# A change to a kernel

A Trainium2 kernel in raw Bass. Each change is traced through the code before it is run; then its result is given, and at the end why.

## The inputs

From the reference program:

~~~python
D_MODEL = 1024
BATCH = 1
SEQ = 256
DEPTH = 2
CHUNK = 64
N_META = 16
SB_HEADS = 8
SB_HEAD_DIM = 64
SB_WIDTH = SB_HEADS * SB_HEAD_DIM
CONV_CH = D_MODEL // 2
CONV_K = 31
D_FF = 2816
Q_BLOCK = 128
NORM_EPS = 1e-6
LN_EPS = 1e-5
IN_SIZES = [SB_WIDTH, SB_WIDTH, SB_WIDTH, CONV_CH, CONV_CH, D_MODEL, D_MODEL]
IN_SPLITS = [int(s) for s in np.cumsum(IN_SIZES)[:-1]]
IN_WIDTH = int(sum(IN_SIZES))
N_MIXERS = 4
RMS_EPS = 1e-6
D_FF_2 = ((8 * D_MODEL // 3 + 255) // 256) * 256
DA_HEAD_DIM = 64
DA_HEADS = D_MODEL // (2 * DA_HEAD_DIM)
DA_QBLOCK = 128
RT_HEADS = 4
RT_KEY_DIM = D_MODEL // RT_HEADS
RT_VAL_DIM = 2 * RT_KEY_DIM
RT_CHUNK = 128
SG_WIDTH = 3 * D_MODEL
SG_GROUPS = 8
SG_CHUNK = 128
LRU_WIDTH = ((4 * D_MODEL // 3 + 255) // 256) * 256
LRU_BLOCK = 128
LRU_BLOCKS = LRU_WIDTH // LRU_BLOCK
CONV_WIDTH = 4
RG_C = 8.0
_drawn_inputs = setup_inputs
def setup_inputs(seed=0):
    out = dict(first_inputs(seed))
    for name, value in second_inputs(seed + 1).items():
        if name != "x":
            out[name + "_2"] = value
    return out
def setup_inputs(seed=0):
    import zlib
    import numpy as np
    out = dict(_drawn_inputs(seed))
    spreads = {}
    factors = {'ffn1_norm_2': 3.791,
     'ffn2_norm_2': 5.923,
     'da_q_gain_2': 4.668,
     'da_k_gain_2': 5.247,
     'da_subln_2': 10.688,
     'rt_subln_2': 58.0}
    for name, (base, spread) in spreads.items():
        noise = np.random.default_rng([zlib.crc32(name.encode()), seed]).standard_normal(out[name].shape)
        drawn = base * np.exp(spread * noise) if base else spread * noise
        out[name] = __import__('jax').numpy.asarray(drawn.astype(out[name].dtype))
    for name, factor in factors.items():
        out[name] = (out[name] * factor).astype(out[name].dtype)
    return out
~~~

## The kernel

This version passes the check below. Parts that the changes do not touch are left out, as marked.

~~~python
import math
from contextlib import ExitStack
import numpy as np
import concourse.bass as bass
from concourse import mybir
D = 1024
KD = D // 128
META = 16
SEQ = 256
T = META + SEQ
FF = 2816
FT = FF // 128
HALF = FT // 2
K8 = KD * 128
K11 = HALF * 128
RING = 4
X_PARTS = 4
X_TILES = KD // X_PARTS
CONV_K = 31
CH = 4
SB_HEADS = 8
DA_HEADS = 8
# ... lines 23 to 27 left out
FINAL = PHASES.index("final")
LAST_MIX = FINAL - 2
STREAM = {
    "ffn": [(2 * FT, K8), (2 * KD, K11)],
    "mix": [(36, K8), (8, K8), (8, K8)],
    "da": [(24, K8), (8, K8)],
# ... lines 34 to 40 stand in the diff
        out.append(dict(P=p, P8=p8, P11=p11, A=a, F=f))
        for count, cols in STREAM[kind]:
            p += count
            if cols == K8:
                p8 += count
# ... lines 46 to 64 left out
PLACE = [*(t for c in CONV_ORDER for t in (12 + c, 16 + c)), *range(8, 12), *QK_PLACE, *range(28, 36), *range(20, 28)]
FIRST_PANELS = 16
IN_PANELS = 36
A_SLOT, B_SLOT, V_SLOT, Q_SLOT, K_SLOT, G_SLOT = 12, 16, 8, 0, 4, 20
# ... lines 69 to 71 left out
    both = [t for pair in zip(b, a[lead:]) for t in pair]
# ... lines 73 to 79 left out
MIX_BANKS = 3
V_BANKS = (6, 7, 5)
TAP_BANK = 3
FOUR_BANKS = 4 * RT_HEADS + 8
TAP_RING = 4
# ... lines 85 to 93 stand in the diff
    ALU = mybir.AluOpType
    ACT = mybir.ActivationFunctionType
    AX = mybir.AxisListType
    ctx = ExitStack()
    with ctx:
        def sb(name, shape, dt=f32, where=None):
            return (where or ctx).enter_context(nc.sbuf_tensor(name, shape, dt))
        def sem(name):
            return ctx.enter_context(nc.semaphore(name))
        raw = sb("raw", [128, RING, K11])
        whi = sb("whi", [128, RING, K11], f32r)
        wlo = sb("wlo", [128, RING, K11], f32r)
        h = sb("h", [128, KD, T])
        u_hi = sb("u_hi", [128, KD, T], f32r)
        u_lo = sb("u_lo", [128, KD, T], f32r)
        sq = sb("sq", [128, T])
        ssq = sb("ssq", [128, T])
        R = sb("R", [128, T])
        epsilons = sb("epsilons", [128, 3])
        rms_eps, ln_eps, one = (epsilons[:, i:i + 1] for i in range(3))
        consts = sb("consts", [128, CONSTS, 128])
        mean_d, mean_512, mean_128, mean_64, ident, ones_f, tri_f = (consts[:, i, :] for i in range(7))
# ... lines 116 to 160 left out
        with ExitStack() as area:
            dist = sb("dist", [128, 384], f32, area)
            dist_r = sb("dist_r", [128, 384], f32r, area)
            slope_r = sb("slope_r", [128, DA_HEADS, 128], f32r, area)
            dqk = sb("dqk", [128, 2, 2, SEQ], f32, area)
            dsq = sb("dsq", [128, 2, SEQ], f32, area)
            drq = sb("drq", [128, 2, SEQ], f32, area)
# ... lines 168 to 176 stand in the diff
            da_ = sb("da_", [128, 384], f32, area)
            dT_hi = sb("dT_hi", [128, 2, 384], f32r, area)
# ... lines 179 to 183 left out
            dy_hi = sb("dy_hi", [128, DA_HEADS, SEQ], f32r, area)
            dy_lo = sb("dy_lo", [128, DA_HEADS, SEQ], f32r, area)
# ... lines 186 to 206 left out
        bank = [ctx.enter_context(nc.psum_tensor(f"bank{i}", [128, 512], f32)) for i in range(6)]
# ... lines 208 to 210 left out
        raw_loaded = [sem(f"raw_loaded{i}") for i in range(RING)]
        hi_ready, lo_ready, panel_used = sem("hi_ready"), sem("lo_ready"), sem("panel_used")
        a_evac = sem("a_evac")
        h_done, u_hi_ready, u_ready = sem("h_done"), sem("u_hi_ready"), sem("u_ready")
# ... lines 215 to 232 left out
        m_hi_ready, m_ready, gate_done = (sem(s) for s in ("m_hi_ready", "m_ready", "gate_done"))
        r2_log, d_ro_log, d_rq_log, r_ro_log = (
            sem(s) for s in ("r2_log", "d_ro_log", "d_rq_log", "r_ro_log"))
        qk_hi_ready, qk_ready, vt_full, v_hi_ready, v_ready = (
            sem(s) for s in ("qk_hi_ready", "qk_ready", "vt_full", "v_hi_ready", "v_ready"))
        z_full, az_done, e_done, l_done, nlk_done = (
            sem(s) for s in ("z_full", "az_done", "e_done", "l_done", "nlk_done"))
        lk_hi_ready, lk_ready, c_full = (sem(s) for s in ("lk_hi_ready", "lk_ready", "c_full"))
        at_hi_ready, at_ready = (sem(s) for s in ("at_hi_ready", "at_ready"))
# ... lines 242 to 249 stand in the diff
            sem(s) for s in ("d_t_full", "d_T_hi", "d_T_ready", "d_av_full", "d_o_done", "d_osq"))
        d_osum, d_ro_done, d_on_done, d_y_hi, d_y_ready = (
            sem(s) for s in ("d_osum", "d_ro_done", "d_on_done", "d_y_hi", "d_y_ready"))
        r_vt_full, r_v_hi, r_v_ready, r_qk_hi, r_qk_ready, r_s_full = (
            sem(s) for s in ("r_vt_full", "r_v_hi", "r_v_ready", "r_qk_hi", "r_qk_ready", "r_s_full"))
        r_dec, r_at_done, r_at_hi, r_at_ready, r_av_full, r_o_done = (
            sem(s) for s in ("r_dec", "r_at_done", "r_at_hi", "r_at_ready", "r_av_full", "r_o_done"))
        r_osq, r_osum, r_ro_done, r_on_done = (sem(s) for s in ("r_osq", "r_osum", "r_ro_done", "r_on_done"))
# ... lines 258 to 265 left out
        def products(pe, out, slot, k, x_hi, x_lo, first, last):
            w_h, w_l = whi[:, slot, k * 128:k * 128 + 128], wlo[:, slot, k * 128:k * 128 + 128]
            pe.matmul(out, w_h, x_hi, start=first, stop=False)
            pe.matmul(out, w_h, x_lo, start=False, stop=False)
            return pe.matmul(out, w_l, x_hi, start=False, stop=last)
        def act_split(act, n, it=0):
            if not isinstance(it, int) or n < PANELS:
                act.wait_ge(raw_loaded[n % RING], 16 * (n // RING + 1) + 16 * it)
                if n >= RING:
                    act.wait_ge(panel_used, n - RING + 1 + RING * it)
                act.activation(whi[:, n % RING, 0:COLS[n]], raw[:, n % RING, 0:COLS[n]],
                               ACT.Copy).then_inc(hi_ready, 1)
        def dve_split(dve, n, it=0):
            if not isinstance(it, int) or n < PANELS:
                dve.wait_ge(hi_ready, n + 1 + RING * it)
                dve.tensor_tensor(wlo[:, n % RING, 0:COLS[n]], raw[:, n % RING, 0:COLS[n]],
                                  whi[:, n % RING, 0:COLS[n]], ALU.subtract).then_inc(lo_ready, 1)
# ... lines 283 to 309 left out
        def pool_update(pool, y):
# ... lines 311 to 317 left out
            for f in range(KD):
# ... lines 319 to 323 left out
                else:
                    pool.wait_ge(ssq_done, KD * n + f)
                    pool.tensor_tensor(sq[:, win(y)], h[:, f, win(y)], h[:, f, win(y)],
                                       ALU.mult).then_inc(sq_done, 1)
                    pool.wait_ge(sq_done, (KD - 1) * (n - 1) + f)
                    pool.tensor_tensor(ssq[:, win(y)], ssq[:, win(y)], sq[:, win(y)],
                                       ALU.add).then_inc(ssq_done, 1)
                    if y == FINAL:
                        pool.wait_ge(gsq_done, f + 1)
                        if f > 1:
                            pool.wait_ge(gssq_done, f - 1)
# ... lines 335 to 341 stand in the diff
            return 0 if t <= RT_HEADS else 1
        def panel_bank(j):
# ... lines 344 to 369 left out
        def act_rsqrt(act, out, src, eps, log_done, count, done):
            act.activation(out, src, ACT.Ln, bias=eps).then_inc(log_done, 1)
            act.wait_ge(log_done, count)
            act.activation(out, out, ACT.Exp, scale=-0.5).then_inc(done, 1)
# ... lines 374 to 409 left out
        def _(pe):
# ... lines 411 to 436 left out
            def out_proj(y, n0, per_tile, tiles, x, ready, count, N, lag=3):
                group = RING // per_tile
                with pe.Fori(0, KD // group) as it:
                    for j in range(group):
                        pe.wait_ge(h_done, KD * (y + 1) + j - 1 + group * it)
                        for q in range(per_tile):
                            n = n0 + per_tile * j + q
                            pe.wait_ge(lo_ready, n + 1 + RING * it)
                            for k in range(tiles):
                                K, last = q * tiles + k, per_tile * tiles - 1
                                if j == 0 and (K == 0 or K > last - lag):
                                    pe.wait_ge(ready, count - (lag if K == 0 else last - K))
                                mm = products(pe, bank[4 + j % 2][:, 0:N], n % RING, k, *x(K),
                                              K == 0, K == last)
                            mm.then_inc(panel_used, 1)
            def mix(y, l):
                b = BASE[y]
                P, A = b["P"], b["A"]
# ... lines 455 to 486 left out
                def transpose_v():
                    pe.wait_ge(const_loaded, CONST_LOADS * 16)
                    pe.wait_ge(a_evac, A + 12)
                    vf = proj[:, :, :].rearrange("p a t -> p (a t)")
                    for bk, s0 in zip(V_BANKS, KEY_AT):
                        for f in range(4):
                            at = (V_SLOT + f) * T + s0
                            mm = pe.transpose(bank[bk][:, f * 128:f * 128 + 128], vf[:, at:at + 128], ident)
                        mm.then_inc(vt_full, 1)
# ... lines 496 to 541 left out
                for part in range(2):
                    for p in range(4):
# ... lines 544 to 548 left out
                        for ff in range(2):
                            g = 36 + 8 * part + 2 * p + ff
                            pe.wait_ge(a_evac, A + g - MIX_BANKS + 1)
                            for k in range(4):
# ... lines 553 to 556 left out
                                mm = products(pe, bank[g % MIX_BANKS][:, 0:N2], n % RING, 4 * ff + k, x_hi,
# ... lines 558 to 561 left out
            def in_panel2(y, j, acc=None):
                b = BASE[y]
                acc = j if acc is None else acc
                pe.wait_ge(lo_ready, b["P"] + j + 1)
                pe.wait_ge(a_evac, b["A"] + acc - (1 if acc < FOUR_BANKS + 2 else 3))
                for k in range(KD):
                    if j == 0 and k in (0, KD - 2, KD - 1):
                        pe.wait_ge(u_ready, u_base(y) + (KD - 2 if k == 0 else k + 1))
                    mm = products(pe, bank[panel_bank(acc)][:, 0:SEQ], (b["P"] + j) % RING, k, u_hi[:, k, META:T],
                                  u_lo[:, k, META:T], k == 0, k == KD - 1)
                mm.then_inc(panel_used, 1)
            def da(y):
# ... lines 574 to 580 stand in the diff
                        if k0 == 0:
                            pe.wait_ge(lo_ready, n + 1)
                        for k in range(k0, k1):
                            first = f % 2 == 0 and k == 0
                            w_h, w_l = (w[:, n % RING, k * 128:k * 128 + 128] for w in (whi, wlo))
                            for i, (w, x) in enumerate(((w_h, dy_hi), (w_h, dy_lo), (w_l, dy_hi))):
                                mm = pe.matmul(bank[f // 2][:, SEQ * (f % 2):SEQ * (f % 2) + SEQ], w, x[:, k, :],
                                               start=(first and i == 0), stop=(k == KD - 1 and i == 2),
                                               skip_group_check=True)
                        if k1 == KD:
                            mm.then_inc(panel_used, 1)
# ... lines 592 to 594 left out
                              start=True, stop=True).then_inc(d_qksum, 1)
                def scores(hd):
# ... lines 597 to 602 stand in the diff
                        for n, (qq, kk) in enumerate(((dn_hi, dn_hi), (dn_hi, dn_lo), (dn_lo, dn_hi))):
                            for m in range(2):
                                rows = slice(64 * m, 64 * m + 64)
                                pe.matmul(bank[6 + m][:, c0:c0 + w],
                                          qq[rows, 0, 128 * i:128 * i + 128], kk[rows, 1, 0:w],
                                          start=(i == 0 and n == 0), stop=False, skip_group_check=True)
                    for m in range(2):
                        mm = pe.matmul(bank[6 + m][:, 0:384], slope_r[:, hd, :], dist_r[:, :],
                                       start=False, stop=True, skip_group_check=True)
                    mm.then_inc(d_s_full, 1)
                def transpose_a(hd):
                    pe.wait_ge(d_a_done, 2 * (hd + 1))
                    if hd >= 1:
                        pe.wait_ge(d_T_ready, hd)
# ... lines 617 to 703 stand in the diff
                def v_panel(hd, q):
                    n = b["P"] + 8 * hd + 4 + q
                    pe.wait_ge(lo_ready, n + 1)
                    if q == 0 and hd >= 1:
                        pe.wait_ge(r_v_ready, 2 * hd)
                    for kk in range(2):
                        k = 2 * q + kk
                        w_h, w_l = (w[:, n % RING, 512 * kk:512 * kk + 512] for w in (whi, wlo))
                        for i in range(2):
                            tok = slice(META + 128 * i, META + 128 * i + 128)
                            pe.matmul(bank[2 + i][:, :], u_hi[:, k, tok], w_h, start=(k == 0), stop=False)
                            pe.matmul(bank[2 + i][:, :], u_lo[:, k, tok], w_h, start=False, stop=False)
                            mm = pe.matmul(bank[2 + i][:, :], u_hi[:, k, tok], w_l, start=False, stop=(k == KD - 1))
# ... lines 717 to 719 left out
                for t in range(RT_HEADS + 2):
                    for c in range(8):
# ... lines 722 to 727 left out
                        if t == 0 and c == 1:
                            for i in range(2):
                                mm = pe.matmul(bank[6][:, 2 * i:2 * i + 2], ssq[:, META + 128 * i:META + 128 * i + 128],
# ... lines 731 to 784 left out
        def _(act):
# ... lines 786 to 793 left out
            act_split(act, 1)
            act_split(act, 2)
            for f in range(KD):
                act.activation(x_square(f), h[:, f, :], ACT.Square).then_inc(x_sq_done, 1)
                if f == 3:
                    act_split(act, 3)
# ... lines 800 to 809 stand in the diff
                    for q in range(per_tile):
                        act_split(act, n0 + per_tile * f + q + RING)
            def ffn(y):
                b, W = BASE[y], win(y)
# ... lines 814 to 841 left out
            def mix(y, l):
                b = BASE[y]
                P, A, H = b["P"], b["A"], SB_HEADS * l
# ... lines 845 to 861 left out
                def panel(j):
                    act_split(act, P + j + RING)
                    if 12 <= j < 20:
                        f = (j - 12) // 2
                        act.wait_ge(a_evac, A + j + 1)
                        act.activation(qk[:, f if j % 2 else 8 + f, :], proj[:, PLACE[j], :],
                                       ACT.Copy).then_inc(qk_hi_ready, 1)
# ... lines 869 to 888 left out
                for t in range(SB_HEADS + 3):
# ... lines 890 to 940 left out
                    if t == NORM_HEAD + 1:
                        for c in range(CH):
                            act.wait_ge(yn_done, CH * l + c + 1)
                            act.activation(proj[:, A_SLOT + c, W2], proj[:, A_SLOT + c, W2], ACT.Silu,
                                           scale=conv_w(l, c, CONV_K + 1), bias=conv_w(l, c, CONV_K + 2))\
# ... lines 946 to 962 left out
            def da(y):
                b = BASE[y]
                P, A = b["P"], b["A"]
                act_norm(act, y)
                def normed_hi(hd):
                    act.wait_ge(d_on_done, hd + 1)
                    act.activation(dy_hi[:, hd, :], don[:, hd % 2, :], ACT.Copy).then_inc(d_y_hi, 1)
# ... lines 970 to 978 stand in the diff
                              d_rq_log, hd + 1, d_rq_done)
                def weights_high(hd):
                    act.wait_ge(d_t_full, hd + 1)
                    act.activation(dT_hi[:, hd % 2, :], bank[5][:, 0:384], ACT.Copy).then_inc(d_T_hi, 1)
                def exps(hd):
                    act.wait_ge(d_nmax, 2 * (hd + 1))
                    for i, (c0, w) in enumerate(((0, 128), (128, 256))):
                        for m in range(2):
                            j = 2 * i + m
                            act.activation(dp[:, m, c0:c0 + w], bank[6 + m][:, c0:c0 + w], ACT.Exp,
                                           bias=dst[:, 4 + j:5 + j], accum_out=dst[:, 8 + j:9 + j])\
                               .then_inc(d_exps, 1)
                def qk_high(hd):
                    act.wait_ge(d_n_done, 2 * (hd + 1))
                    if hd >= 1:
# ... lines 994 to 1000 stand in the diff
                    act.wait_ge(d_o_done, hd + 1)
                    if hd >= 2:
                        act.wait_ge(d_osum, hd - 1)
                    act.activation(dosq[:, hd % 2, :], do_[:, hd % 2, :], ACT.Square).then_inc(d_osq, 1)
# ... lines 1005 to 1060 stand in the diff
                act_norm(act, y)
                def gated_hi(j):
                    act.wait_ge(r_p_done, j + 1)
                    act.activation(ry_hi[:, j, :], rp[:, j % 2, :], ACT.Copy).then_inc(r_y_hi, 1)
                for t in range(RT_HEADS + 2):
                    for c in range(8):
# ... lines 1067 to 1070 left out
                        if 1 <= t <= RT_HEADS and c == 0:
# ... lines 1072 to 1076 left out
                            act.activation(rdec[:, :], rdist[:, :], ACT.Exp,
                                           scale=math.log(1.0 - 2.0 ** (-5 - hd))).then_inc(r_dec, 1)
# ... lines 1079 to 1126 left out
        def _(dve):
# ... lines 1128 to 1138 left out
            dve.tensor_tensor(sl[:, :, :], sl[:, :, :], gt[:, :, :], ALU.add).then_inc(x_sum, 1)
            dve.wait_ge(x_sum, 3)
            dve.tensor_tensor(ssq[:, :], sl[:, 0, :], sl[:, 1, :], ALU.add).then_inc(ssq_done, KD)
# ... lines 1142 to 1148 stand in the diff
                    dve.wait_ge(panel_used, n0 + (f // 2 * 2 + 2 if sources and f < RING else per_tile * (f + 1)))
                    dve.scalar_tensor_tensor(out=h[:, f, W], in0=src, scalar=factor,
                                             in1=h[:, f, W], op0=ALU.mult, op1=ALU.add).then_inc(h_done, 1)
                    if per_tile == 1 and f > 0:
                        dve_update(dve, y + 1, f - 1)
# ... lines 1154 to 1160 stand in the diff
                W = win(y)
                dve.wait_ge(R_sq_ready, 1)
                dve.tensor_tensor(R_sq[:, W], R_sq[:, W], NORM[:, SEQ:2 * SEQ], ALU.mult).then_inc(R2_mean, 1)
                dve.wait_ge(R_ready, norm_count(y) + 1)
                dve.wait_ge(R2_ready, 1)
                dve.tensor_tensor(R[:, W], R2[:, W], R_sq[:, W], ALU.mult).then_inc(R_joined, 1)
                dve.wait_ge(lam_exp, 1)
                dve.scalar_tensor_tensor(out=lam2[:, 2:3], in0=lam2[:, 1:2], scalar=LAM_INIT, in1=lam2[:, 0:1],
                                         op0=ALU.subtract, op1=ALU.subtract).then_inc(lam_step, 1)
                dve.wait_ge(R_joined, 1)
            def ffn(y):
                b, N, W = BASE[y], width(y), win(y)
# ... lines 1173 to 1192 left out
                            tile(b["P"] + 2 * p, b["A"] + 2 * p, b["F"] + p, 2 * it + p, p, it, False)
# ... lines 1194 to 1200 left out
                        tile(b["P"] + 2 * p, b["A"] + 2 * p, b["F"] + p, p, p, 0, False, split=(p == 1))
                with dve.Fori(2 if y == FINAL + 1 else (1 if y == 0 else 0), FT // 2 - 1) as it:
                    for p in range(2):
                        tile(b["P"] + 2 * p, b["A"] + 2 * p, b["F"] + p, 2 * it + p, p, it, False)
                for p in range(2):
                    f = FT - 2 + p
                    tile(b["P"] + 2 * f, b["A"] + 2 * f, b["F"] + f, f, p, 0, True)
                out_proj(y, b["P"] + 2 * FT, 2, 0.5, N)
            def mix(y, l):
                b = BASE[y]
                P, A, H = b["P"], b["A"], SB_HEADS * l
# ... lines 1212 to 1214 left out
                def read_out(j):
                    dve.wait_ge(panel_used, P + j + 1)
                    cols = T if j < 20 else N2
                    src, dst = bank[j % MIX_BANKS][:, 0:cols], proj[:, PLACE[j], T - cols:T]
                    if 12 <= j < 20 and j % 2 == 0:
                        dve.scalar_tensor_tensor(out=dst, in0=src, scalar=64 ** -0.5, in1=R[:, :],
                                                 op0=ALU.mult, op1=ALU.mult).then_inc(a_evac, 1)
                    else:
                        dve.tensor_tensor(dst, src, R[:, T - cols:T], ALU.mult).then_inc(a_evac, 1)
                    dve_split(dve, P + j + RING)
# ... lines 1225 to 1250 left out
                def panel(j):
                    read_out(j)
                    if 13 <= j < 21:
                        qk_lo(j - 13)
# ... lines 1255 to 1326 left out
                for p in range(4):
# ... lines 1328 to 1338 left out
                    for f in (2 * p, 2 * p + 1):
                        dve.wait_ge(m_hi_ready, KD * l + f + 1)
                        dve.tensor_tensor(qk[:, KD + f, W2], proj[:, G_SLOT + f, W2], qk[:, f, W2],
                                          ALU.subtract).then_inc(m_ready, 1)
                dve_split(dve, P + 43 + RING)
                out_proj(y, P + 44, 1, 1.0, N2)
            def da(y):
                b = BASE[y]
# ... lines 1347 to 1374 stand in the diff
                    dve.tensor_reduce(dst[:, 6:8], pair67[:, :, 128:384], AX.X, ALU.max, negate=True).then_inc(d_nmax, 1)
                def qk_normed(hd):
                    dve.wait_ge(d_rq_done, hd + 1)
                    for i, g in enumerate((q_gain, k_gain)):
                        dve.scalar_tensor_tensor(out=dn[:, i, :], in0=dqk[:, hd % 2, i, :], scalar=g,
                                                 in1=drq[:, i, :], op0=ALU.mult,
                                                 op1=ALU.mult).then_inc(d_n_done, 1)
                def qk_low(hd):
                    dve.wait_ge(d_n_hi, hd + 1)
                    dve.tensor_tensor(dn_lo[:, :, :], dn[:, :, :], dn_hi[:, :, :], ALU.subtract).then_inc(d_n_ready, 1)
                def weights(hd):
# ... lines 1386 to 1396 left out
                    for i, (c0, w) in enumerate(((0, 128), (128, 256))):
                        dve.wait_ge(d_t1, 2 * hd + i + 1)
                        dve.scalar_tensor_tensor(out=da_[:, c0:c0 + w], in0=dp[:, 0, c0:c0 + w],
                                                 scalar=dst[:, 12 + 2 * i:13 + 2 * i], in1=dt1[:, c0:c0 + w],
                                                 op0=ALU.mult, op1=ALU.add).then_inc(d_a_done, 1)
                def weights_low(hd):
                    dve.wait_ge(d_T_hi, hd + 1)
                    dve.tensor_tensor(dT_lo[:, hd % 2, :], bank[5][:, 0:384], dT_hi[:, hd % 2, :], ALU.subtract)\
                       .then_inc(d_T_ready, 1)
                def out_copy(hd):
                    dve.wait_ge(d_av_full, hd + 1)
                    if hd >= 2:
                        dve.wait_ge(d_osq, hd - 1)
# ... lines 1410 to 1470 stand in the diff
                dve.wait_ge(R_ready, norm_count(y) + 1)
                def normed(f):
                    dve.scalar_tensor_tensor(out=ro[:, f, :], in0=ro[:, f, :], scalar=rt_gain(f), in1=rro[:, :],
                                             op0=ALU.mult, op1=ALU.mult).then_inc(r_on_done, 1)
                def gated(j):
                    dve.wait_ge(r_silu, j + 1)
                    dve.wait_ge(r_on_done, 4 * (j // 4 + 1))
                    dve.tensor_tensor(rp[:, j % 2, :], ro[:, j, :], rsg[:, j % 2, :], ALU.mult).then_inc(r_p_done, 1)
# ... lines 1479 to 1618 left out
CONSTS = 10
# ... lines 1620 to 1631 left out
def kernel(**inputs):
# ... lines 1633 to 1637 left out
    def panels(w, tiles):
        K, F = w.shape
# ... lines 1640 to 1644 left out
    p8, p11 = [], []
# ... lines 1646 to 1648 left out
    for l in range(2):
        feed_forward(x["ffn1_w_gate"][l], x["ffn1_w_up"][l], x["ffn1_w_down"][l])
        w = panels(x["w_in"][l], 8)
        p8.append(w[PLACE])
        p8.extend([pairs(x["w_conv_out"][l]), pairs(x["w_attn_out"][l]), panels(x["w_out"][l], 8)])
        feed_forward(x["ffn2_w_gate"][l], x["ffn2_w_up"][l], x["ffn2_w_down"][l])
    for l in range(2):
        w = x["ffn1_w_in_2"][l]
# ... lines 1657 to 1663 stand in the diff
            for hd in range(RT_HEADS):
                p8.append(w[[2 * hd, 2 * hd + 1, 8 + 2 * hd, 9 + 2 * hd]])
                v = x["rt_w_in_2"][0][:, 2048 + 512 * hd:2560 + 512 * hd]
                p8.append(v.reshape(4, 2, 128, 512).transpose(0, 2, 1, 3).reshape(4, 128, K8))
            p8.append(w[32:48])
# ... lines 1669 to 1696 left out
~~~

## The check

Each version is built for the chip and then run in the instruction-level simulator with its race detector on. The run must end, and the outputs must be finite and agree with the reference within bounds. A version can fail by a data race, a semaphore race, a deadlock, NaN or inf, wrong values, a read of memory that it has not written, or a refusal by the build. The simulator fills memory that was never written with NaN and refuses most reads of bytes that still belong to an earlier tile. The race detector takes semaphore waits and drains, with what follows from them, as order. Queue order serves between TensorE's matmuls and transposes, except in the row-tile case below; on another engine it does not order a compute instruction's write after an earlier compute instruction's read, whatever the distance. It also counts as data races, when nothing orders them, two engines on one PSUM bank and 32-partition quadrant, reads included; two matmuls from different row tiles of one tiling mode into one bank and quadrant; and two Pool instructions in which different Q7 cores both read or both write the same 16 partitions, the cores being counted from each operand's start partition. A wait on an engine's compute instruction covers its earlier compute instructions. Most reads of SBUF or PSUM bytes last written under another tensor's name are refused, padding included.

## Change 1, to the kernel above

~~~diff
--- before.py
+++ after.py
@@ -34,7 +34,7 @@
     "rt": [(48, K8), (16, K8)],
     "final": [],
 }
-ACCS = {"ffn": 2 * FT, "mix": 36 + 16, "da": 24, "rt": 32, "final": 0}
+ACCS = {"ffn": 2 * FT, "mix": 36 + 16, "da": 16, "rt": 32, "final": 0}
 def bases():
     out, p, p8, p11, a, f = [], 0, 0, 0, 0, 0
     for kind in PHASES:
@@ -85,9 +85,10 @@
 def head_panel(half):
     j = FIRST_PANELS + half
     return range(j, j + 1) if j < IN_PANELS else range(0)
-V_LAG = 3
+V_LAG = 2
+LAST_BANKS = (4, 5, 6, 2)
 DA_PANELS = [(part, t - (V_LAG if part == 2 else 0)) for t in range(DA_HEADS + V_LAG) for part in range(3)]
-DA_PANELS = [(part, hd) for part, hd in DA_PANELS if 0 <= hd < DA_HEADS]
+DA_PANELS = [(part, n) for part, n in DA_PANELS if 0 <= n < DA_HEADS]
 def build(nc, w8, w11, xT, small, cst, lam, outT):
     f32 = mybir.dt.float32
     f32r = mybir.dt.float32r
@@ -168,9 +169,11 @@
             dn = sb("dn", [128, 2, SEQ], f32, area)
             dn_hi = sb("dn_hi", [128, 2, SEQ], f32r, area)
             dn_lo = sb("dn_lo", [128, 2, SEQ], f32r, area)
-            dv = sb("dv", [128, SEQ], f32, area)
-            dv_hi = sb("dv_hi", [128, 2, SEQ], f32r, area)
-            dv_lo = sb("dv_lo", [128, 2, SEQ], f32r, area)
+            dR = sb("dR", [128, 4], f32, area)
+            dv_hi = sb("dv_hi", [128, 2, 512], f32r, area)
+            dv_lo = sb("dv_lo", [128, 2, 512], f32r, area)
+            dw_hi = sb("dw_hi", [128, K8], f32r, area)
+            dw_lo = sb("dw_lo", [128, K8], f32r, area)
             dp = sb("dp", [128, 2, 384], f32, area)
             dst = sb("dst", [128, 16], f32, area)
             dt1 = sb("dt1", [128, 384], f32, area)
@@ -242,8 +245,9 @@
         o_full, ao_hi_ready, ao_ready = (sem(s) for s in ("o_full", "ao_hi_ready", "ao_ready"))
         d_sq_done, d_qksum, d_rq_done, d_n_done, d_n_hi, d_n_ready = (
             sem(s) for s in ("d_sq_done", "d_qksum", "d_rq_done", "d_n_done", "d_n_hi", "d_n_ready"))
-        d_vt_full, d_v_hi, d_v_ready, d_s_full, d_bias_ready = (
-            sem(s) for s in ("d_vt_full", "d_v_hi", "d_v_ready", "d_s_full", "d_bias_ready"))
+        d_v_hi, d_v_ready, d_s_full, d_bias_ready = (
+            sem(s) for s in ("d_v_hi", "d_v_ready", "d_s_full", "d_bias_ready"))
+        d_R_full, d_R_log, d_R_ready = (sem(s) for s in ("d_R_full", "d_R_log", "d_R_ready"))
         d_nmax, d_exps, d_rec, d_c1, d_t1, d_a_done = (
             sem(s) for s in ("d_nmax", "d_exps", "d_rec", "d_c1", "d_t1", "d_a_done"))
         d_t_full, d_T_hi, d_T_ready, d_av_full, d_o_done, d_osq = (
@@ -335,7 +339,7 @@
                         pool.tensor_tensor(gssq[:, win(y)], (gsq[:, 0, :] if f == 1 else gssq)[:, win(y)],
                                            gsq[:, f % 2, win(y)], ALU.add).then_inc(gssq_done, 1)
         def out_sum(hd):
-            return bank[3][:, SEQ:2 * SEQ] if hd < 4 else bank[4][:, 0:SEQ]
+            return bank[3][:, SEQ:2 * SEQ] if hd < 4 else bank[4 if hd % 2 == 0 else 2][:, 0:SEQ]
         def rt_acc(t, c):
             return 4 * t + c if t < RT_HEADS else 4 * RT_HEADS + 8 * (t - RT_HEADS) + c
         def norm_step(t):
@@ -574,7 +578,7 @@
                 b = BASE[y]
                 def out_tiles(f0, f1, k0, k1):
                     if k0 == 0:
-                        pe.wait_ge(a_evac, b["A"] + (23 if f1 <= 2 else 24))
+                        pe.wait_ge(a_evac, b["A"] + 16)
                     pe.wait_ge(d_y_ready, k1)
                     for f in range(f0, f1):
                         n = b["P"] + 24 + f
@@ -597,6 +601,7 @@
                     pe.wait_ge(d_n_ready, hd + 1)
                     if hd == 0:
                         pe.wait_ge(d_bias_ready, DA_HEADS + 1)
+                        pe.wait_ge(d_R_log, 1)
                     else:
                         pe.wait_ge(d_exps, 4 * hd)
                     for i, (c0, w) in enumerate(((0, 128), (128, 256))):
@@ -617,87 +622,101 @@
                     for at in (0, 128, 256):
                         mm = pe.transpose(bank[5][:, at:at + 128], da_[:, at:at + 128], ident)
                     mm.then_inc(d_t_full, 1)
-                def transpose_v(hd):
-                    pe.wait_ge(a_evac, b["A"] + DA_PANELS.index((2, hd)) + 1)
-                    if hd >= 1:
-                        pe.wait_ge(d_v_ready, hd)
-                    for i in range(2):
-                        mm = pe.transpose(bank[2][:, 128 * i:128 * i + 128],
-                                          dv[:, 128 * i:128 * i + 128], ident)
-                    mm.then_inc(d_vt_full, 1)
+                def v_panel(p):
+                    n = b["P"] + DA_PANELS.index((2, p))
+                    pe.wait_ge(lo_ready, n + 1)
+                    if p % 2 == 0 and p >= 2:
+                        pe.wait_ge(d_v_ready, p)
+                    for kk in range(4):
+                        k = 4 * (p % 2) + kk
+                        w_h, w_l = (w[:, n % RING, 256 * kk:256 * kk + 256] for w in (whi, wlo))
+                        for i in range(2):
+                            tok = slice(META + 128 * i, META + 128 * i + 128)
+                            out = bank[2][:, 256 * i:256 * i + 256]
+                            pe.matmul(out, u_hi[:, k, tok], w_h, start=(k == 0 and i == 0), stop=False,
+                                      skip_group_check=True)
+                            pe.matmul(out, u_lo[:, k, tok], w_h, start=False, stop=False, skip_group_check=True)
+                            mm = pe.matmul(out, u_hi[:, k, tok], w_l, start=False, stop=(k == KD - 1),
+                                           skip_group_check=True)
+                    mm.then_inc(panel_used, 1)
                 def weighted_values(hd):
                     pe.wait_ge(d_T_ready, hd + 1)
-                    pe.wait_ge(d_v_ready, hd + 1)
+                    pe.wait_ge(d_v_ready, 2 * (hd // 2 + 1))
                     if hd >= 1:
                         pe.wait_ge(d_o_done, hd)
                     if 1 <= hd < 5:
-                        pe.wait_ge(d_ro_done, hd)
+                        pe.wait_ge(d_ro_log, hd)
                     for i, (c0, t0) in enumerate(((0, 0), (256, 128))):
                         for n, (vv, aa) in enumerate(((dv_hi, dT_hi), (dv_hi, dT_lo), (dv_lo, dT_hi))):
-                            mm = pe.matmul(bank[3][:, t0:SEQ], vv[:, hd % 2, 128 * i:128 * i + 128],
+                            at = 256 * i + 128 * (hd % 2)
+                            mm = pe.matmul(bank[3][:, t0:SEQ], vv[:, hd // 2 % 2, at:at + 128],
                                            aa[:, hd % 2, c0:c0 + SEQ - t0], start=(i == 0 and n == 0),
                                            stop=(i == 1 and n == 2), skip_group_check=True)
                     mm.then_inc(d_av_full, 1)
                 def out_sums(hd):
                     pe.wait_ge(d_osq, hd + 1)
-                    if hd >= 5:
-                        pe.wait_ge(d_ro_done, hd)
+                    if hd == 5:
+                        pe.wait_ge(d_v_ready, DA_HEADS)
+                    if hd >= 6:
+                        pe.wait_ge(d_ro_log, hd - 1)
                     pe.matmul(out_sum(hd), mean_128, dosq[:, hd % 2, :], start=True,
                               stop=True, skip_group_check=True).then_inc(d_osum, 1)
                 for t in range(DA_HEADS):
-                    in_panel2(y, DA_PANELS.index((0, t)))
+                    in_panel2(y, DA_PANELS.index((0, t)), 2 * t)
                     if t == 0:
                         pe_norm(pe, y)
                     if t >= 2:
                         scores(t - 2)
+                    if t >= 5:
+                        out_sums(t - 5)
                     if t >= 3:
                         transpose_a(t - 3)
-                    if t >= 4:
-                        transpose_v(t - 4)
                     if t >= 1:
                         qk_sums(t - 1)
-                    in_panel2(y, DA_PANELS.index((1, t)))
+                    in_panel2(y, DA_PANELS.index((1, t)), 2 * t + 1)
+                    if t == 0:
+                        for i in range(2):
+                            mm = pe.matmul(bank[6][:, 2 * i:2 * i + 2], ssq[:, META + 128 * i:META + 128 * i + 128],
+                                           mean_d[:, 0:2], start=True, stop=True, skip_group_check=True)
+                        mm.then_inc(d_R_full, 1)
                     if t >= 4:
                         weighted_values(t - 4)
                     if t >= V_LAG:
-                        in_panel2(y, DA_PANELS.index((2, t - V_LAG)))
-                    if t >= 4:
-                        out_sums(t - 4)
-                in_panel2(y, DA_PANELS.index((2, 5)))
-                transpose_v(4)
+                        v_panel(t - V_LAG)
+                v_panel(6)
+                scores(6)
+                out_sums(3)
+                transpose_a(5)
                 qk_sums(7)
-                scores(6)
-                transpose_a(5)
-                in_panel2(y, DA_PANELS.index((2, 6)))
+                v_panel(7)
                 weighted_values(4)
-                transpose_v(5)
-                in_panel2(y, DA_PANELS.index((2, 7)))
-                transpose_v(6)
+                out_tiles(0, 2, 0, 3)
+                scores(7)
                 out_sums(4)
+                transpose_a(6)
                 weighted_values(5)
-                scores(7)
-                transpose_a(6)
-                out_tiles(0, 2, 0, 3)
+                out_tiles(2, RING, 0, 3)
                 out_sums(5)
-                transpose_v(7)
                 weighted_values(6)
-                out_tiles(2, RING, 0, 3)
-                out_sums(6)
                 transpose_a(7)
                 out_tiles(0, RING, 3, 4)
+                out_sums(6)
                 weighted_values(7)
                 out_tiles(0, RING, 4, 5)
                 out_sums(7)
-                out_tiles(0, RING, 5, 7)
-                out_tiles(0, RING, DA_HEADS - 1, DA_HEADS)
+                out_tiles(0, RING, 5, 6)
+                out_tiles(0, RING, 6, 7)
+                out_tiles(0, RING, 7, 8)
                 for f in range(RING, KD):
                     n = b["P"] + 24 + f
                     pe.wait_ge(lo_ready, n + 1)
-                    if f >= RING + 2:
-                        pe.wait_ge(h_done, KD * (y + 1) + f - 1)
                     for k in range(KD):
-                        mm = products(pe, bank[4 + f % 2][:, 0:SEQ], n % RING, k, dy_hi[:, k, :], dy_lo[:, k, :],
-                                      k == 0, k == KD - 1)
+                        w_h, w_l = (w[:, k * 128:k * 128 + 128] if f == RING else ring[:, n % RING, k * 128:k * 128 + 128]
+                                    for w, ring in ((dw_hi, whi), (dw_lo, wlo)))
+                        out = bank[LAST_BANKS[f - RING]][:, 0:SEQ]
+                        pe.matmul(out, w_h, dy_hi[:, k, :], start=(k == 0), stop=False)
+                        pe.matmul(out, w_h, dy_lo[:, k, :], start=False, stop=False)
+                        mm = pe.matmul(out, w_l, dy_hi[:, k, :], start=False, stop=(k == KD - 1))
                     mm.then_inc(panel_used, 1)
             def rt(y):
                 b = BASE[y]
@@ -800,10 +819,11 @@
             act_split(act, RING)
             act_split(act, RING + 1)
             act.wait_ge(eps_set, 3)
-            def out_proj(y, n0, per_tile):
+            def out_proj(y, n0, per_tile, split_ahead=0):
                 for f in range(KD):
                     if per_tile == 1 and f < KD - 1:
-                        act_split(act, n0 + f + RING)
+                        if f >= split_ahead:
+                            act_split(act, n0 + f + RING)
                         act_update(act, y + 1, f)
                         continue
                     act_update(act, y + 1, f)
@@ -970,9 +990,11 @@
                 def out_factor(hd):
                     act.wait_ge(d_osum, hd + 1)
                     act_rsqrt(act, dro[:, hd % 2, :], out_sum(hd), rms_eps, d_ro_log, hd + 1, d_ro_done)
-                def v_high(hd):
-                    act.wait_ge(d_vt_full, hd + 1)
-                    act.activation(dv_hi[:, hd % 2, :], bank[2][:, 0:SEQ], ACT.Copy).then_inc(d_v_hi, 1)
+                def v_high(g):
+                    act.wait_ge(panel_used, P + DA_PANELS.index((2, 2 * g + 1)) + 1)
+                    for i in range(2):
+                        act.activation(dv_hi[:, g % 2, 256 * i:256 * i + 256], bank[2][:, 256 * i:256 * i + 256], ACT.Copy,
+                                       scale=dR[:, 2 * i:2 * i + 1]).then_inc(d_v_hi, 1)
                 def qk_factor(hd):
                     act.wait_ge(d_qksum, hd + 1)
                     act_rsqrt(act, drq[:, :, :].rearrange("p a t -> p (a t)"), bank[4][:, :], rms_eps,
@@ -994,7 +1016,7 @@
                         act.wait_ge(d_s_full, hd)
                     act.activation(dn_hi[:, :, :], dn[:, :, :], ACT.Copy).then_inc(d_n_hi, 1)
                 def qk_squares(hd):
-                    act.wait_ge(a_evac, A + DA_PANELS.index((1, hd)) + 1)
+                    act.wait_ge(a_evac, A + 2 * hd + 2)
                     for i in range(2):
                         act.activation(dsq[:, i, :], dqk[:, hd % 2, i, :], ACT.Square).then_inc(d_sq_done, 1)
                 def out_squares(hd):
@@ -1005,56 +1027,60 @@
                 def split(part, hd):
                     act_split(act, P + DA_PANELS.index((part, hd)) + RING)
                 for t in range(DA_HEADS):
+                    if t == 4:
+                        act.wait_ge(d_R_ready, 1)
+                    if t >= 4 and t % 2 == 0:
+                        v_high(t // 2 - 2)
+                    split(0, t)
+                    if t == 1:
+                        act.wait_ge(d_R_full, 1)
+                        act_rsqrt(act, dR[:, :], bank[6][:, 0:4], rms_eps, d_R_log, 1, d_R_ready)
                     if t >= 5:
                         out_factor(t - 5)
-                    split(0, t)
-                    if t >= 4:
-                        v_high(t - 4)
+                    if t >= 2:
+                        exps(t - 2)
+                    if t >= 3:
+                        weights_high(t - 3)
                     if t >= 1:
                         qk_factor(t - 1)
-                    if t >= 3:
-                        weights_high(t - 3)
+                    split(1, t)
+                    qk_squares(t)
+                    if t >= 1:
+                        qk_high(t - 1)
+                    if t >= 4:
+                        out_squares(t - 4)
                     if t >= 5:
                         normed_hi(t - 5)
-                    if t >= 2:
-                        exps(t - 2)
-                    if t >= 1:
-                        qk_high(t - 1)
-                    split(1, t)
-                    if t >= 4:
-                        out_squares(t - 4)
-                    qk_squares(t)
                     if t >= V_LAG:
                         split(2, t - V_LAG)
+                v_high(2)
+                split(2, 6)
                 out_factor(3)
-                split(2, 5)
-                v_high(4)
+                exps(6)
                 qk_factor(7)
                 weights_high(5)
+                qk_high(7)
+                split(2, 7)
                 normed_hi(3)
-                exps(6)
-                qk_high(7)
-                split(2, 6)
+                v_high(3)
                 out_squares(4)
-                v_high(5)
-                split(2, 7)
-                v_high(6)
+                act.wait_ge(raw_loaded[(P + 28) % RING], 16 * ((P + 28) // RING + 1))
+                act.activation(dw_hi[:, :], raw[:, (P + 28) % RING, 0:K8], ACT.Copy).then_inc(hi_ready, 1)
+                exps(7)
+                weights_high(6)
+                out_squares(5)
                 out_factor(4)
-                out_squares(5)
-                weights_high(6)
+                weights_high(7)
                 normed_hi(4)
-                exps(7)
+                out_squares(6)
                 out_factor(5)
-                v_high(7)
-                out_squares(6)
+                out_factor(6)
                 normed_hi(5)
-                out_factor(6)
-                weights_high(7)
+                out_squares(7)
                 normed_hi(6)
-                out_squares(7)
                 out_factor(7)
-                normed_hi(DA_HEADS - 1)
-                out_proj(y, P + 24, 1)
+                normed_hi(7)
+                out_proj(y, P + 24, 1, split_ahead=1)
             def rt(y):
                 b = BASE[y]
                 P, A = b["P"], b["A"]
@@ -1142,7 +1168,7 @@
             dve_split(dve, RING)
             dve.tensor_tensor(both_gains[:, :], gain[:, FINAL, :], gain[:, FINAL + 1, :], ALU.mult).then_inc(gains_joined, 1)
             dve_split(dve, RING + 1)
-            def out_proj(y, n0, per_tile, factor, N, sources=None):
+            def out_proj(y, n0, per_tile, factor, N, sources=None, split_ahead=0):
                 W = win(y if N == width(y) else y + 1)
                 for f in range(KD):
                     src = sources[f] if sources else bank[4 + f % 2][:, 0:N]
@@ -1154,7 +1180,8 @@
                     if f == KD - 1:
                         dve_update(dve, y + 1, f)
                     for q in range(per_tile):
-                        dve_split(dve, n0 + per_tile * f + q + RING)
+                        if f >= split_ahead:
+                            dve_split(dve, n0 + per_tile * f + q + RING)
                         if per_tile == 2 and q == 0 and f < KD - 1:
                             dve_update(dve, y + 1, f)
             def final_factor(y):
@@ -1347,28 +1374,28 @@
                 P, A, W = b["P"], b["A"], win(y)
                 dve.wait_ge(lam_step, 5)
                 dve.wait_ge(R_ready, norm_count(y) + 1)
-                def read_out(j, dst):
-                    dve.wait_ge(panel_used, P + j + 1)
-                    dve.tensor_tensor(dst, bank[j % 2][:, 0:SEQ], R[:, W], ALU.mult).then_inc(a_evac, 1)
-                    dve_split(dve, P + j + RING)
+                def evac(part, hd):
+                    dve.wait_ge(panel_used, P + DA_PANELS.index((part, hd)) + 1)
+                    dve.tensor_tensor(dqk[:, hd % 2, part, :], bank[part][:, 0:SEQ], R[:, W], ALU.mult).then_inc(a_evac, 1)
+                def split(part, hd):
+                    dve_split(dve, P + DA_PANELS.index((part, hd)) + RING)
                 def normed_lo(hd):
                     dve.wait_ge(d_y_hi, hd + 1)
                     dve.tensor_tensor(dy_lo[:, hd, :], don[:, hd % 2, :], dy_hi[:, hd, :],
                                       ALU.subtract).then_inc(d_y_ready, 1)
-                def panel(part, hd):
-                    if part == 2 and hd >= 1:
-                        dve.wait_ge(d_vt_full, hd)
-                    read_out(DA_PANELS.index((part, hd)), dv[:, :] if part == 2 else dqk[:, hd % 2, part, :])
                 def normed(hd):
                     dve.wait_ge(d_ro_done, hd + 1)
                     if hd >= 2:
                         dve.wait_ge(d_y_ready, hd - 1)
                     dve.scalar_tensor_tensor(out=don[:, hd % 2, :], in0=do_[:, hd % 2, :], scalar=sub_gain, in1=dro[:, hd % 2, :],
                                              op0=ALU.mult, op1=ALU.mult).then_inc(d_on_done, 1)
-                def v_low(hd):
-                    dve.wait_ge(d_v_hi, hd + 1)
-                    dve.tensor_tensor(dv_lo[:, hd % 2, :], bank[2][:, 0:SEQ], dv_hi[:, hd % 2, :],
-                                      ALU.subtract).then_inc(d_v_ready, 1)
+                def v_low(g):
+                    dve.wait_ge(d_v_hi, 2 * (g + 1))
+                    for i in range(2):
+                        dve.scalar_tensor_tensor(out=dv_lo[:, g % 2, 256 * i:256 * i + 256],
+                                                 in0=bank[2][:, 256 * i:256 * i + 256], scalar=dR[:, 2 * i:2 * i + 1],
+                                                 in1=dv_hi[:, g % 2, 256 * i:256 * i + 256], op0=ALU.mult,
+                                                 op1=ALU.subtract).then_inc(d_v_ready, 1)
                 def row_max(hd):
                     dve.wait_ge(d_s_full, hd + 1)
                     dve.tensor_reduce(dst[:, 4:6], pair67[:, :, 0:128], AX.X, ALU.max, negate=True).then_inc(d_nmax, 1)
@@ -1410,61 +1437,62 @@
                         dve.wait_ge(d_on_done, hd - 1)
                     dve.tensor_copy(do_[:, hd % 2, :], bank[3][:, 0:SEQ]).then_inc(d_o_done, 1)
                 for t in range(DA_HEADS):
-                    panel(0, t)
-                    if t >= 4:
-                        v_low(t - 4)
+                    if t >= 4 and t % 2 == 0:
+                        v_low(t // 2 - 2)
+                    evac(0, t)
                     if t >= 2:
                         row_max(t - 2)
+                    split(0, t)
                     if t >= 5:
                         normed(t - 5)
+                    if t >= 2:
+                        weights(t - 2)
+                    if t >= 3:
+                        weights_low(t - 3)
+                    evac(1, t)
                     if t >= 1:
                         qk_normed(t - 1)
-                    panel(1, t)
-                    if t >= 3:
-                        weights_low(t - 3)
                     if t >= 4:
                         out_copy(t - 4)
+                    split(1, t)
                     if t >= 1:
                         qk_low(t - 1)
                     if t >= 5:
                         normed_lo(t - 5)
-                    if t >= 2:
-                        weights(t - 2)
                     if t >= V_LAG:
-                        panel(2, t - V_LAG)
+                        split(2, t - V_LAG)
+                v_low(2)
+                row_max(6)
+                split(2, 6)
                 normed(3)
-                panel(2, 5)
-                v_low(4)
+                weights(6)
                 qk_normed(7)
-                row_max(6)
                 weights_low(5)
+                out_copy(4)
+                qk_low(7)
+                split(2, 7)
+                row_max(7)
+                v_low(3)
                 normed_lo(3)
-                qk_low(7)
-                panel(2, 6)
-                out_copy(4)
-                weights(6)
-                v_low(5)
-                panel(2, 7)
-                v_low(6)
                 out_copy(5)
+                weights_low(6)
+                weights(7)
                 normed(4)
-                row_max(7)
-                weights_low(6)
+                weights_low(7)
+                out_copy(6)
                 normed_lo(4)
-                weights(7)
-                v_low(7)
+                dve.wait_ge(hi_ready, P + 29)
+                dve.tensor_tensor(dw_lo[:, :], raw[:, (P + 28) % RING, 0:K8], dw_hi[:, :], ALU.subtract).then_inc(lo_ready, 1)
                 normed(5)
-                out_copy(6)
+                out_copy(7)
+                normed(6)
                 normed_lo(5)
-                normed(6)
-                weights_low(7)
                 normed_lo(6)
-                out_copy(7)
                 normed(7)
-                normed_lo(DA_HEADS - 1)
+                normed_lo(7)
                 out_proj(y, P + 24, 1, 1.0, SEQ,
                          [bank[f // 2][:, SEQ * (f % 2):SEQ * (f % 2) + SEQ] if f < RING
-                          else bank[4 + f % 2][:, 0:SEQ] for f in range(KD)])
+                          else bank[LAST_BANKS[f - RING]][:, 0:SEQ] for f in range(KD)], split_ahead=1)
             def rt(y):
                 b = BASE[y]
                 P, A, W = b["P"], b["A"], win(y)
@@ -1657,7 +1685,8 @@
         feed_forward(w[:, :FF], w[:, FF:], x["ffn1_w_out_2"][l])
         if l == 0:
             w = panels(x["da_w_in_2"][0], 8)
-            p8.append(w[[part * DA_HEADS + hd for part, hd in DA_PANELS]])
+            v = x["da_w_in_2"][0][:, 2048:].reshape(2, 4, 128, 4, 256).transpose(3, 0, 2, 1, 4).reshape(8, 128, K8)
+            p8.append(_np.stack([v[n] if part == 2 else w[part * DA_HEADS + n] for part, n in DA_PANELS]))
             p8.append(panels(x["da_w_out_2"][0], 8))
         else:
             w = panels(x["rt_w_in_2"][0], 8)
~~~

### Trace

**Step 1. Hunks in order.**
- `ACCS["da"]` goes from 24 to 16, so later `a_evac` bases shift.
- `V_LAG` is 2, `LAST_BANKS = (4, 5, 6, 2)` is new, and the panel order follows.
- SBUF: `dv` goes; `dR` comes; `dv_hi/dv_lo` grow to two by 512; `dw_hi/dw_lo` of 1024 columns are new.
- Semaphores: `d_vt_full` goes; `d_R_full`, `d_R_log`, `d_R_ready` come.
- `out_sum`: heads 4 and 6 on bank 4, heads 5 and 7 on bank 2.
- PE: `out_tiles` waits for 16; `scores(0)` waits for `d_R_log`; `v_panel` replaces `transpose_v`; `dR` sums go in bank 6; the schedule and the last four output tiles change.
- ACT and DVE: `split_ahead`, `v_high`, `v_low`, `evac`/`split` and new orders.
- Host: V weights are packed by `v`, stacked with `_np.stack`.

**Step 2. Counts and panel order.** `DA_PANELS` gives (0,0),(1,0),(0,1),(1,1), then from t=2 triples: (0,t)=3t-2, (1,t)=3t-1, (2,t-2)=3t; t=7 gives 19, 20, 21; the tail gives (2,6)=22 and (2,7)=23. PE issues exactly this order, and ACT and DVE split in it, up to P+27. `evac` increments `a_evac` 16 times, agreeing with `ACCS` and `A + 16`. `in_panel2(..., 2*t)` waits for A+2t-1, which is the evacuation of (0,t-1) from bank 0. The old `bank[j % 2]` read for j below 24 shows which bank `panel_bank` gives. Counts agree.

**Step 3. V packing.** `reshape(2,4,128,4,256).transpose(3,0,2,1,4)` gives (group, half, row, kk, column), so panel p=2g+half. PE uses `k = 4 * (p % 2) + kk` and 256 columns per kk: rows 128k match. The output is tokens by two heads' 128 columns. `at = 256 * i + 128 * (hd % 2)` picks head 2g or 2g+1. Correct. The definition of `_np` falls in left-out lines.

**Step 4. Accumulation in bank 2.** Only `k == 0 and i == 0` starts. The Trainium skill's PSUM page says such a start clears the whole bank's bits, so the i=1 half's first product overwrites and the rest add. Panel 2g+1 opens with k=4 and adds. No other matmul touches bank 2 between the two panels, since `out_sums(5)` comes after `v_panel(7)`. Sound.

**Step 5. Does `v_panel` overwrite bank 2 too early?** p=2 waits `d_v_ready` 2; `v_low(0)` increments twice. p=4 waits 4, p=6 waits 6. ACT `v_high(g)` waits for panel 2g+1; DVE waits `d_v_hi` 2(g+1), so the two readers do not collide. `dv_hi[0]` is rewritten by `v_high(2)` after panel (2,5) at t=7; its readers on PE, `weighted_values(0)` and (1), were at t=4 and 5. `v_high(3)` waits for (2,7), after `weighted_values(3)`. Ordered.

**Step 6. `dR`.** PE writes `bank[6][:, 0:4]` after `pe_norm`, from `ssq` and `mean_d[:, 0:2]`: token-major means. ACT takes Ln, waits `d_R_log`, takes Exp; `v_high` follows `d_R_ready`; DVE sees it through `d_v_hi`. `scores(0)` overwrites bank 6 only after `d_R_log`. `ssq` is rewritten only after `h_done` of this phase, behind PE. `pe_norm`'s bank is not printed, but rt does the same bank 6 sum.

**Step 7. Bank 3 and `out_sum`.** `weighted_values(1..4)` waits `d_ro_log` hd, the Ln that read the upper half; the Exp works in SBUF, so the log count suffices. `out_sums(4)` on bank 4 follows `d_osq` 5; ACT's `out_squares(4)` stands after `qk_factor(7)`, whose Ln read bank 4. `out_sums(5)` waits `d_v_ready` 8. `out_sums(6)` waits `d_ro_log` 5 and `out_sums(7)` waits 6. Each bank has been read.

**Step 8. Buffers under the new orders.** `evac(0,t)` overwrites `dqk` read by `qk_normed(t-2)`; DVE's `qk_low(t-2)` waited `d_n_hi`, and ACT had waited `d_n_done`. `dn` rewritten by `qk_normed(t-1)`: `row_max(t-2)` waited `d_s_full`, behind `d_n_ready`. `dsq`: `qk_squares(t)` stands after `qk_factor(t-1)`, which waited `d_qksum`. `dro`: `out_factor(6)` stands after `normed_hi(4)`, `out_factor(7)` after `normed_hi(5)`. `don` has `d_y_ready`. `do_` has `d_on_done` and `d_osq`.

**Step 9. Does `weights` now overwrite `da_` under the transposes?** `weights(t-2)` now precedes `weights_low(t-3)`, whereas before it followed; the old `d_T_hi` wait implied that `transpose_a(t-3)` was done. At step t, `row_max(t-2)` proves only `scores(t-2)`, which PE issues before `transpose_a(t-3)`. So order on `da_` must come from a wait inside `weights` that covers the transposes, such as one on `d_t_full`. Its first lines are left out. The writes to `dst` and `dt1` are covered anyway: ACT's `d_nmax` wait covers DVE's earlier `weights`, and `d_exps` returns that. This one stays open. The file's habit is to state such waits (`qk_high` waits `d_s_full`, `transpose_a` waits `d_T_ready`), and eleven hidden lines have room for it.

**Step 10. Tail walk for deadlock.** PE: `v_panel(6)` needs `v_low(2)`, first in DVE's tail. `scores(6)`, `out_sums(3)`, `transpose_a(5)` need t=7 work. `weighted_values(4)` needs `out_factor(3)`'s Ln, fed by `out_sums(3)`. `scores(7)` needs `qk_low(7)`, behind `out_copy(4)`, fed by `weighted_values(4)`; and `exps(6)`. `out_sums(4)` needs `out_squares(4)`, behind `v_high(3)`, fed by `v_panel(7)`. `weighted_values(5)` needs `weights_low(5)` and `out_copy(4)`. `out_sums(5)` needs `out_squares(5)` after `weights_high(6)`, fed by `transpose_a(6)`. `transpose_a(7)` needs `weights(7)` and `weights_low(6)`. `weighted_values(7)` needs `weights_low(7)` and `out_copy(6)`. `out_sums(7)` needs `out_squares(7)`, behind `out_factor(6)`, fed by `out_sums(6)`. DVE's `normed(6)` follows `out_copy(7)`, fed by `weighted_values(7)`. No cycle.

**Step 11. The `dw` panel.** P+28 goes to `dw_hi` without a `panel_used` wait, since no ring slot is overwritten. `hi_ready` becomes P+29, DVE waits for it, `lo_ready` becomes P+29, and PE waits n+1=P+29. `split_ahead=1` skips only P+28 in both engines, so P+29 comes next with `panel_used` P+26, given by `out_tiles(..., 7, 8)`. The raw refill's waits are left out, but both increments are kept.

**Step 12. Last banks.** Banks 4, 5, 6, 2 are written after `d_y_ready` 8, behind `out_factor(7)`, `weights_low(7)` and `exps(7)`. DVE's `sources` name the same banks, and each of the last four tiles has a bank of its own, so the dropped `h_done` wait is not needed. Operand kinds are legal: one PSUM input in `v_low`. The area grows by 11 KiB; the total cannot be formed.

**Step 13. Weighing.** Nothing printed fails. The riskiest new access is `weights` writing `da_` ahead of `weights_low`; only an unseen wait that covers the transposes, such as one on `d_t_full`, would close it, and a data race is the alternative. Among printed accesses the riskiest is `out_sums(5)` in bank 2, closed by `pe.wait_ge(d_v_ready, DA_HEADS)`. The forecast is a pass.

Verdict before the run: it passes the check (chance of passing: 71 in 100).

### Result

The version passed the check.

## Why change 1 passed

A near version failed with a data race:

~~~text
PsumBankConflict: PSUM bank conflict (core 0): DVE READ(bank2) and the earlier Activation READ(bank2) both use PSUM bank 2, partitions 0-31, and nothing orders them: the earlier instruction is Activation instruction #1092 and engine DVE is only synchronized with Activation instructions through #1091.
Prior Instruction I-12261 : ACT Activation out=[dt.float32r@dv_hi_set+256:[[1024, 128], [1, 256]]] in=[dt.float32@bank2_set+256:[[512, 128], [1, 256]], 0, dt.float32@dR_set+2:[[4, 128], [1, 1]], 0] func=ActivationFunctionType.Copy  update:S[d_v_hi]++1
[cut]
~~~

From that version to this one:

~~~diff
--- before.py
+++ after.py
@@ -1391,6 +1391,6 @@
                                              op0=ALU.mult, op1=ALU.mult).then_inc(d_on_done, 1)
                 def v_low(g):
+                    dve.wait_ge(d_v_hi, 2 * (g + 1))
                     for i in range(2):
-                        dve.wait_ge(d_v_hi, 2 * g + i + 1)
                         dve.scalar_tensor_tensor(out=dv_lo[:, g % 2, 256 * i:256 * i + 256],
                                                  in0=bank[2][:, 256 * i:256 * i + 256], scalar=dR[:, 2 * i:2 * i + 1],
~~~

The place where it breaks most easily is bank 2 once a pair of V heads is finished. `v_high(g)` has ACT read both halves of the bank in two activations, each with `.then_inc(d_v_hi, 1)`, and `v_low(g)` has DVE read both halves too.

This version puts `dve.wait_ge(d_v_hi, 2 * (g + 1))` ahead of DVE's first read, so both ACT reads are complete.

The near version waited `2 * g + i + 1` inside the loop. At i=0 the count 2g+1 covers only ACT's first half, so DVE could read columns 0 to 255 while ACT read 256 to 511. The bytes are disjoint, yet the bank and the quadrants are the same. The message shows it: ACT #1092 reads `bank2_set+256` with `dR_set+2`, the i=1 copy, and DVE is synchronized only through #1091. The DVE instruction is not printed; likely it is the i=0 subtract.

The deciding rule is in the check's text and in the Trainium skill's PSUM page: two engines on one bank and quadrant at once collide, reads included, even at disjoint columns. The page reports the hardware error measured for a ScalarE read with a VectorE read.

In the other direction, PE refills bank 2 only after `d_v_ready`: p for panels 2, 4 and 6, and `DA_HEADS` before `out_sums(5)`.

The trace in hindsight. Step 5 decided it: the wait for 2(g+1) keeps the two readers of bank 2 apart, which is the line that the near version lacks. Step 9 rested on left-out lines: the opening of `weights` is not printed, and the passing run shows that no race on `da_` was reported, without showing which wait orders it. Step 2 inferred `panel_bank` from the old reads, step 6 took `pe_norm`'s bank from the rt code, and step 11 left the raw refill unseen; the pass settles these for the simulator. Step 13 named `out_sums(5)` as the riskiest printed access, while the near run failed at `v_low`.

To carry over. When two engines read the column halves of one PSUM bank, in the same quadrants, in turn, and the first engine does not wait for the second between its own reads, check that the second engine's first read waits for the first engine's last read of that bank, not merely for the matching half.
